# A change to a kernel

A Trainium2 kernel in raw Bass. Each change is traced through the code before it is run; then its result is given, and at the end why.

## The inputs

From the reference program:

~~~python
D_MODEL = 1024
BATCH = 1
SEQ = 128
DEPTH = 2
DEC_BATCH = 1
DEC_SEQ = 256
PAST_LEN = 128
GRID_W = 64
N_EVEN = (DEPTH + 1) // 2
N_ODD = DEPTH // 2
D_CONV = D_MODEL // 2
CONV_W = 3
MLA_HEADS = 8
NOPE_DIM = 64
ROPE_DIM = 32
V_DIM = (D_MODEL // 2) // MLA_HEADS
QK_DIM = NOPE_DIM + ROPE_DIM
Q_RANK = 3 * D_MODEL // 8
KV_RANK = D_MODEL // 4
AX_FREQS = ROPE_DIM // 4
ROPE_BASE = 10000.0
Q_BLOCK = 128
EV_SPLITS = [D_CONV, 2 * D_CONV, 3 * D_CONV, 3 * D_CONV + Q_RANK, 3 * D_CONV + Q_RANK + KV_RANK]
EV_IN = 3 * D_CONV + Q_RANK + KV_RANK + ROPE_DIM
EV_MIX = D_CONV + MLA_HEADS * V_DIM
CHUNK = 128
D_GM = D_MODEL
GM_GROUPS = 8
GM_CH = D_GM // GM_GROUPS
N_EXPERTS = 16
N_GROUPS = 4
EXP_PER_GROUP = N_EXPERTS // N_GROUPS
TOP_K = 2
D_EXPERT = D_MODEL // 4
EPS = 1e-6
kernel_name = "hybrid_flow_prefix_conv_mla_gmlp_moe"
_drawn_inputs = setup_inputs
def setup_inputs(seed: int = 0) -> dict:
    key = jax.random.key(seed)
    ks = iter(jax.random.split(key, 40))
    nrm = lambda shape, sc: jax.random.normal(next(ks), shape, jnp.float32) * sc
    D = D_MODEL
    return {
        "x_prompt": nrm((BATCH, SEQ, D), 1.0),
        "x_sample": nrm((DEC_BATCH, DEC_SEQ, D), 1.0),
        "cache_ckv": nrm((DEC_BATCH, N_EVEN, PAST_LEN, KV_RANK), 1.0),
        "cache_krope": nrm((DEC_BATCH, N_EVEN, PAST_LEN, ROPE_DIM), 1.0),
        "c": nrm((DEC_BATCH, D), 1.0),
        "c_ctx": nrm((D,), 1.0),
        "w_ada": nrm((DEPTH, D, 6 * D), 0.5 * D ** -0.5),
        "b_ada": nrm((DEPTH, 6 * D), 0.02),
        "g_mix": 1.0 + nrm((DEPTH, D), 0.02),
        "g_ffn": 1.0 + nrm((DEPTH, D), 0.02),
        "g_final": 1.0 + nrm((D,), 0.02),
        "ev_w_in": nrm((N_EVEN, D, EV_IN), D ** -0.5),
        "conv_w": nrm((N_EVEN, CONV_W, D_CONV), CONV_W ** -0.5),
        "q_norm_g": 1.0 + nrm((N_EVEN, Q_RANK), 0.02),
        "w_q_up": nrm((N_EVEN, Q_RANK, MLA_HEADS * QK_DIM), Q_RANK ** -0.5),
        "kv_norm_g": 1.0 + nrm((N_EVEN, KV_RANK), 0.02),
        "w_kv_up": nrm((N_EVEN, KV_RANK, MLA_HEADS * (NOPE_DIM + V_DIM)), KV_RANK ** -0.5),
        "ev_w_out": nrm((N_EVEN, EV_MIX, D), EV_MIX ** -0.5),
        "gm_w_in": nrm((N_ODD, D, 2 * D_GM), D ** -0.5),
        "gm_v_g": 1.0 + nrm((N_ODD, D_GM), 0.02),
        "gm_w_s": nrm((N_ODD, GM_GROUPS, CHUNK, CHUNK), CHUNK ** -0.5),
        "gm_b_s": 1.0 + nrm((N_ODD, GM_GROUPS, CHUNK), 0.02),
        "gm_w_out": nrm((N_ODD, D_GM, D), D_GM ** -0.5),
        "router_w": nrm((D, N_EXPERTS), D ** -0.5),
        "router_b": nrm((N_EXPERTS,), 0.01),
        "moe_w1": nrm((DEPTH, N_EXPERTS, D, D_EXPERT), D ** -0.5),
        "moe_w3": nrm((DEPTH, N_EXPERTS, D, D_EXPERT), D ** -0.5),
        "moe_w2": nrm((DEPTH, N_EXPERTS, D_EXPERT, D), D_EXPERT ** -0.5),
    }
def setup_inputs(seed=0):
    import zlib
    import numpy as np
    out = dict(_drawn_inputs(seed))
    spreads = {}
    factors = {'cache_krope': 3.249,
     'g_final': 2.916,
     'q_norm_g': 8.0,
     'kv_norm_g': 3.053,
     'gm_v_g': 2.997,
     'gm_b_s': 3.735}
    for name, (base, spread) in spreads.items():
        noise = np.random.default_rng([zlib.crc32(name.encode()), seed]).standard_normal(out[name].shape)
        drawn = base * np.exp(spread * noise) if base else spread * noise
        out[name] = __import__('jax').numpy.asarray(drawn.astype(out[name].dtype))
    for name, factor in factors.items():
        out[name] = (out[name] * factor).astype(out[name].dtype)
    return out
~~~

## The kernel

This version passes the check below. Parts that the changes do not touch are left out, as marked.

~~~python
from contextlib import ExitStack
import numpy as np
import concourse.bass as bass
from concourse import mybir
F32 = mybir.dt.float32
ALU = mybir.AluOpType
ACT = mybir.ActivationFunctionType
AX = mybir.AxisListType
P = 128
D = 1024
KD = D // P
TP, TS = 128, 256
T = TP + TS
NT = T // P
PAST = 128
NKEY = T + PAST
LAYERS = 2
# ... lines 18 to 20 left out
NQ, NKV = QR // P, KVR // P
NE, NG, EPG = 16, 4, 4
F = 256
EPS = 1e-6
SCALE = QK ** -0.5
SLOTS = 4
SLOT = 6144
ADA_COLS = 768
ADA_TILES = ADA_COLS // P
# ... lines 30 to 61 stand in the diff
RESIDUALS = ("mix_out", "moe_t")
def bank_of(key):
    return PRODUCT_AT[key] % BANKS, PRODUCT_AT[key] // BANKS
def takes(key):
    n = PRODUCT_AT[key]
    return sum(k[0] not in RESIDUALS for k in PRODUCTS[n % BANKS:n + 1:BANKS])
def residuals(key):
    return sum(k[0] in RESIDUALS for k in PRODUCTS[:PRODUCT_AT[key] + 1])
# ... lines 70 to 76 stand in the diff
        return ("v_up", NKEY // P - 1)
    if kind == "gm_in":
        return ("gm_v", NT - 1, i) if i < 2 else ("gm_u", 4 * (i - 2) + 3)
    return ("mix_out", 0 if kind == "ev_out" else 1, 4 * i + 3)
def build(nc, a, out):
    ctx = ExitStack()
    with ctx:
        def sb(name, shape):
            return ctx.enter_context(nc.sbuf_tensor(name, shape, F32))
        def sem(name):
            return ctx.enter_context(nc.semaphore(name))
        bank = [ctx.enter_context(nc.psum_tensor(f"bank{b}", [P, 512], F32)) for b in range(BANKS)]
        ring = sb("ring", [P, SLOTS, SLOT])
        xT = sb("xT", [P, KD, T])
# ... lines 91 to 95 left out
        cvec = sb("cvec", [P, KD, 2])
# ... lines 97 to 101 left out
        gains = sb("gains_sb", [P, 5, KD])
        mod = sb("mod", [P, LAYERS * 2, HALF_TILES, 2])
        gain1 = sb("gain1", [P, LAYERS * 2, KD, 2])
# ... lines 105 to 107 left out
        ident = sb("ident_sb", [P, P])
# ... lines 109 to 112 left out
        before = sb("before_sb", [P, EPG * EPG])
# ... lines 114 to 158 left out
        ada_row = sb("ada_row", [P, 2, 2 * P])
# ... lines 160 to 162 left out
        s_eq = sb("s_eq", [P, NT * NE])
        s_first = sb("s_first", [P, 2, NT])
# ... lines 165 to 170 stand in the diff
        h_slots = nc.dram_tensor("h_slots", [NE * P, D], F32).ap()
        y_slots = nc.dram_tensor("y_slots", [NE * P, D], F32).ap()
# ... lines 173 to 185 left out
        sm_sum = sb("sm_sum", [P, 2, 4])
        sm_inv = sb("sm_inv", [P, 2, 4])
        ring_full = [sem(f"ring_full{s}") for s in range(SLOTS)]
        full = [sem(f"bank_full{b}") for b in range(BANKS)]
        taken = [sem(f"bank_taken{b}") for b in range(BANKS)]
        s_c, s_consts, s_x, s_cache, s_odd = (sem(n) for n in ("c_in", "consts_in", "x_in", "cache_in", "odd_in"))
        s_zeroc, s_ones, s_csil = sem("silu_c_zeroed"), sem("constants_set"), sem("silu_c")
        s_mod = sem("mod_ready")
        s_sq, s_squ = sem("square_ready"), sem("square_used")
        s_norm, s_hs, s_hp = (sem(n) for n in ("norm_ready", "h_sample", "h_prompt"))
        s_qn, s_kn = sem("q_normed"), sem("kv_normed")
        s_qnope, s_qrope, s_krope, s_kropes = (sem(n) for n in ("q_nope", "q_rope", "k_rope_ready", "k_rope_spread"))
        s_even_key = sem("even_key")
# ... lines 199 to 204 stand in the diff
            return [sem(f"{name}{l}") for l in range(LAYERS)]
        s_expert = layered("expert_done")
# ... lines 207 to 213 left out
        s_back = [[sem(f"y_gathered{l}_{t}") for t in range(NT)] for l in range(LAYERS)]
        s_h = [[sem(f"h_loaded{l}_{b}") for b in range(2)] for l in range(LAYERS)]
        s_yst = [[sem(f"y_stored{l}_{b}") for b in range(2)] for l in range(LAYERS)]
        s_chain = sem("vector_step")
        s_achain = sem("scalar_step")
# ... lines 219 to 226 left out
        def rounds(eng, body):
            last = NE // SLOTS - 1
            body(0, True)
            with eng.Fori(1, last) as i:
                body(i, False)
            body(last, True)
        block = ctx.enter_context(nc.Block())
        @block.sync
        def _(sp):
            def wait_used(n):
                kind, i = CHUNKS[n - SLOTS]
                if kind == "moe":
                    sp.wait_ge(s_expert[i[0]], i[1] + 1)
# ... lines 240 to 248 stand in the diff
            def load_experts(l):
                base = CHUNK_AT[("moe", (l, 0))]
                for n in range(base, base + SLOTS):
                    load(n)
                with sp.Fori(0, NE // SLOTS - 1) as i:
                    for j in range(SLOTS):
                        s = (base + j) % SLOTS
                        sp.wait_ge(s_expert[l], i * SLOTS + (j + 1))
                        sp.dma_start(ring[:, s, :], a["moe"][l, i * SLOTS + (SLOTS + j)]).then_inc(ring_full[s], 16)
            for l in range(LAYERS):
                first = 0 if l == 0 else CHUNK_AT[("moe", (0, NE - 1))] + 1
# ... lines 260 to 263 left out
        def _(pool):
# ... lines 265 to 267 left out
            pool.memset(eps[:, :], EPS).then_inc(s_ones, 1)
            pool.memset(ones_b[:, :], 1.0).then_inc(s_ones, 1)
# ... lines 270 to 276 stand in the diff
            pool.wait_ge(s_zeroed, 16)
            def spread(l):
                for t in range(NT):
                    for c in range(2):
                        key = ("h_row", l, t, c)
                        pool.wait_ge(taken[bank_of(key)[0]], takes(key))
                    for c in range(2):
# ... lines 284 to 289 stand in the diff
                pool.dma_start(h_slot[:, j % 2, :], h_slots[bass.ds(i * (SLOTS * P) + j * P, P), :])\
                    .then_inc(s_h[l][j % 2], 16)
# ... lines 292 to 299 left out
            for l in range(LAYERS):
                pool.wait_ge(s_index, l + 1)
# ... lines 302 to 311 stand in the diff
            def step(ins):
                ins.then_inc(s_achain, 1)
                chain[0] += 1
                act.wait_ge(s_achain, chain[0])
            def product(*key):
                b, turn = bank_of(key)
                act.wait_ge(full[b], turn + 1)
                return bank[b]
            def take(ins, *key):
# ... lines 321 to 328 stand in the diff
            for tile, name in smalls:
                act.dma_start(tile[:], a[name]).then_inc(s_consts, 16)
            act.dma_start(ckvT[:, :, T:NKEY], a["cache_ckv"]).then_inc(s_cache, 16)
            act.wait_ge(s_c, 16)
            act.wait_ge(s_zeroc, 1)
            act.activation(csil[:, :, 0:2], cvec[:], ACT.Silu).then_inc(s_csil, 1)
            def squares(q):
                for k in range(KD):
                    if q == 0 and k == 0:
                        act.wait_ge(s_x, 16)
# ... lines 339 to 342 left out
                    act.activation(sq[:, k % 4, :], xT[:, k, :], ACT.Square).then_inc(s_sq, 1)
# ... lines 344 to 347 left out
            def modulate(q):
                act.wait_ge(s_mod, q + 1)
                for k in range(KD):
# ... lines 351 to 366 stand in the diff
            for j in range(NQ + NKV):
                wait_taken("ev_in", j)
                src = q_a[:, j, :] if j < NQ else ckvT[:, j - NQ, 0:T]
                if j == 4:
                    act.wait_ge(s_squ, squ_n[0] + 1)
                act.activation(sq[:, j % 4, :], src, ACT.Square).then_inc(s_sq, 1)
# ... lines 373 to 395 left out
            def exps(h):
# ... lines 397 to 401 left out
                for c, (ps, lo, hi, dst) in enumerate([(p0, 0, P, 0), (p0, P, 512, P), (p1, 0, 384, 512)]):
                    act.activation(probs[:, b, dst:dst + hi - lo], ps[:, lo:hi], ACT.Exp, bias=sm_neg[:, b, c:c + 1],
                                   scale=SCALE, accum_out=sm_sum[:, b, c:c + 1]).then_inc(s_exp, 1)
            for s in range(HEADS + 3):
                if s < HEADS:
                    exps(s)
                if 2 <= s < HEADS + 2:
# ... lines 409 to 411 left out
                    take(act.activation(probs_t[:, h % 2, 0:512], product("probs_t", h, 0)[:, :], ACT.Identity),
                         "probs_t", h, 0)
                if s >= 3:
# ... lines 415 to 420 stand in the diff
                        b = n % 2
# ... lines 422 to 424 left out
                        act.activation(hiddenT[:, b, :], bank[2 + b][:, 0:F], ACT.Identity).then_inc(s_dht[l], 1)
            def copy_h(l, i, e):
                b = e % 2
                act.wait_ge(s_turn0[l], i * SLOTS + (e + 1))
                act.activation(h_slotT[:, b, 0:512], bank[2][:, :], ACT.Identity).then_inc(s_copy0[l], 1)
# ... lines 430 to 432 left out
            def experts_routed(l):
# ... lines 434 to 436 left out
                def round_(i, static):
                    for j in range(SLOTS):
                        b = j % 2
                        last = static and i > 0
                        act.wait_ge(s_tr[l], i * SLOTS + (j + 1))
                        act.activation(hiddenT[:, b, :], bank[6 + b][:, 0:F], ACT.Identity).then_inc(s_ht[l], 1)
# ... lines 443 to 448 left out
                        act.activation(y_slot[:, b, 0:512], bank[4][:, :], ACT.Identity).then_inc(s_y0[l], 1)
                        act.wait_ge(s_y0[l], i * SLOTS + (j + 1))
                        act.wait_ge(s_y1[l], i * SLOTS + (j + 1))
                        act.dma_start(y_slots[bass.ds(i * (SLOTS * P) + j * P, P), :], y_slot[:, b, :])\
# ... lines 453 to 459 stand in the diff
                    act.activation(moe_out[:, t, :], moe_out[:, t, :], ACT.Identity, scale=weight[:, l, 0, t:t + 1])\
# ... lines 461 to 469 left out
            def moe(l):
# ... lines 471 to 473 left out
                    experts_routed(l)
# ... lines 475 to 496 stand in the diff
                         "gm_v", t, c)
            for j in range(KD):
                take(act.activation(uT[:, j, :], product("gm_u", j)[:, 0:T], ACT.Gelu), "gm_u", j)
                if j == 0:
                    wait_taken("gm_v", NT - 1, 1)
# ... lines 502 to 507 left out
            squares(3)
# ... lines 509 to 514 stand in the diff
            for k in range(KD):
# ... lines 516 to 519 left out
        def _(dve):
            chain = [0]
            def step(ins):
                ins.then_inc(s_chain, 1)
                chain[0] += 1
                dve.wait_ge(s_chain, chain[0])
            def product(*key):
                b, turn = bank_of(key)
                dve.wait_ge(full[b], turn + 1)
                return bank[b]
            def take(ins, *key):
                ins.then_inc(taken[bank_of(key)[0]], 1)
            def wait_taken(*key):
                dve.wait_ge(taken[bank_of(key)[0]], takes(key))
            def tt(o, x, y, op):
# ... lines 535 to 556 stand in the diff
            def normalised(q, k):
                tt(hT[:, k, :], xT[:, k, :], rstd[:, :], ALU.mult).then_inc(s_norm, 1)
            def modulated(q, k):
                dve.wait_ge(s_norm, q * KD + k + 1)
                dve.tensor_scalar(hT[:, k, TP:T], hT[:, k, TP:T], gain1[:, q, k, 1:2], mod[:, q, k, 1:2],
# ... lines 562 to 571 stand in the diff
                    for k in range(KD):
# ... lines 573 to 581 left out
            dve.wait_ge(s_x, 16)
# ... lines 583 to 585 left out
                take(dve.tensor_copy(dst, product("ev_in", j)[:, 0:T]), "ev_in", j)
# ... lines 587 to 617 left out
            for h in range(HEADS):
# ... lines 619 to 625 left out
                tt(qT[NOPE:QK, h, :], qT[NOPE:QK, h, :], rope_t[NOPE:QK, :], ALU.add).then_inc(s_qrope, 1)
# ... lines 627 to 630 left out
            def maxima(h):
# ... lines 632 to 635 left out
                step(dve.reduce_max(sm_max[:, b, 2:3], p1[:, 0:384], AX.X))
                dve.tensor_scalar(sm_neg[:, b, 0:3], sm_max[:, b, 0:3], -SCALE, None, ALU.mult).then_inc(s_max, 1)
            def normalise(h):
                b = h % 2
                dve.wait_ge(s_exp, 3 * h + 3)
                take(dve.reciprocal(sm_inv[:, b, 0:3], sm_sum[:, b, 0:3]), "score", h, 0)
                wait_taken("score", h, 0)
                for c, (lo, hi) in enumerate([(0, P), (P, 512), (512, 896)]):
                    ins = dve.tensor_scalar(probs[:, b, lo:hi], probs[:, b, lo:hi], sm_inv[:, b, c:c + 1], None, ALU.mult)
                take(ins, "score", h, 1)
            for s in range(HEADS + 2):
                if s < HEADS:
                    maxima(s)
                if 1 <= s <= HEADS:
                    normalise(s - 1)
                if s >= 2:
                    h = s - 2
# ... lines 653 to 658 stand in the diff
            def route(l):
                ps = product("logits", l)[:, 0:T].rearrange("p (t g e) -> p t e g", g=4, e=32)[:, :, 0:NE, :]
                take(dve.tensor_reduce(s_score[:, :].rearrange("p (t e) -> p t e", e=NE), ps, AX.X, ALU.add), "logits", l)
                wait_taken("logits", l)
                dve.tensor_scalar(s_sel[:, :], s_score[:, :], 1.0, None, ALU.mult).then_inc(s_logit, 1)
# ... lines 664 to 669 left out
                def ranks(score, groups, gt, ge, rank):
# ... lines 671 to 674 left out
                    first = before[:, :].rearrange("p (a i j) -> p a i j", a=1, j=4).to_broadcast([P, groups, 4, 4])
# ... lines 676 to 717 left out
            def experts_all(l):
# ... lines 719 to 722 left out
                with dve.Fori(0, NE // SLOTS) as i:
                    for j in range(SLOTS):
# ... lines 725 to 728 left out
                        for t in range(NT):
# ... lines 730 to 738 left out
                            for c in range(2):
                                ins = tt(moe_out[:, t, c * 512:c * 512 + 512], moe_out[:, t, c * 512:c * 512 + 512],
# ... lines 741 to 746 left out
            def gate(l, i, e):
                dve.wait_ge(s_silu[l], i * SLOTS + (e + 1))
                tt(hidden[:, e % 2, :], silu[:, e % 2, :], bank[e % 2][:, F:2 * F], ALU.mult).then_inc(s_hid[l], 1)
            def experts_routed(l):
# ... lines 751 to 753 left out
                def round_(i, static):
                    for j in range(SLOTS):
                        last = static and i > 0
# ... lines 757 to 761 left out
                        wait(dve, s_yst[l][j % 2], i * 32 + 16 * (j // 2))
# ... lines 763 to 769 stand in the diff
                        ALU.mult, ALU.add).then_inc(s_sum[l], 1)
# ... lines 771 to 773 left out
            def moe(l):
# ... lines 775 to 778 left out
                chain[0] = steps
# ... lines 780 to 797 stand in the diff
            for t in range(NT):
                stt(v_rows[:, t, :], v_rows[:, t, :], ss[:, 3 + t:4 + t], v_gain, ALU.mult, ALU.mult).then_inc(s_vn, 1)
            for g in range(KD):
# ... lines 801 to 805 left out
                tt(mixT[:, g, :], sg_t[:, g % 2, :], uT[:, g, :], ALU.mult).then_inc(s_sg, 1)
                dve.wait_ge(s_sg, g + 1)
# ... lines 808 to 813 stand in the diff
            for k in range(KD):
                stt(hT[:, k, :], xT[:, k, :], gains[:, 4, k:k + 1], rstd[:, :], ALU.mult, ALU.mult).then_inc(s_y, 1)
        @block.tensor
        def _(pe):
            def opened(*key):
                n = PRODUCT_AT[key]
                if n >= BANKS:
                    emptied(PRODUCTS[n - BANKS])
                return bank[n % BANKS]
            def emptied(key):
                if key[0] in RESIDUALS:
                    pe.wait_ge(s_res, residuals(key))
                else:
                    pe.wait_ge(taken[bank_of(key)[0]], takes(key))
            def closed(ins, *key):
                ins.then_inc(full[bank_of(key)[0]], 1)
            def weights(chunk, columns):
# ... lines 831 to 863 stand in the diff
                for k in range(tiles):
# ... lines 865 to 872 left out
            def norm(q):
# ... lines 874 to 878 left out
            def transposed(key, w, j, x, q=None):
# ... lines 880 to 884 left out
                closed(mm, *key)
# ... lines 886 to 892 stand in the diff
                ev_in(n)
            sq_at[0] = 0
            mean_squares(("q_norm",), NQ, 1)
# ... lines 896 to 920 left out
            def score(h):
# ... lines 922 to 930 left out
                mm = pe.matmul(ps[:, P:512], qT[0:QK, h, TP:TP + P], kT[0:QK, h, TP:NKEY], start=True, stop=True)
                closed(mm, "score", h, 0)
                ps = opened("score", h, 1)
                mm = pe.matmul(ps[:, 0:384], qT[0:QK, h, TP + P:T], kT[0:QK, h, TP:NKEY], start=True, stop=True)
                closed(mm, "score", h, 1)
            def turn(h):
                emptied(("score", h, 1))
                pr = probs[:, h % 2, :]
                tiles = [0] + [x for kt in range(3) for x in (1 + kt, 4 + kt)]
                for c, part in enumerate((tiles[:4], tiles[4:])):
                    ps = opened("probs_t", h, c)
                    for n, x in enumerate(part):
                        mm = pe.transpose(ps[:, n * P:n * P + P], pr[:, x * P:x * P + P], ident[:, :])
                    closed(mm, "probs_t", h, c)
            def attend(h):
# ... lines 946 to 956 left out
                closed(mm, "attend", h)
# ... lines 958 to 963 stand in the diff
                    attend(s - 2)
            def mix_out(l):
# ... lines 966 to 971 left out
            def dispatch(l):
# ... lines 973 to 983 left out
                for t in range(NT):
                    for c in range(2):
                        ps = opened("h_row", l, t, c)
# ... lines 987 to 992 stand in the diff
                pe.matmul(ps[:, 0:NT * NE], earlier_b[:, :], top_b[:, :], start=True, stop=False)
# ... lines 994 to 999 left out
            def experts_all(l):
                chunk = CHUNK_AT[("moe", (l, 0))]
                with pe.Fori(0, NE // SLOTS) as i:
                    def up(n, tiles):
                        j, t = n // NT, n % NT
                        s, turn = (chunk + j) % SLOTS, (chunk + j) // SLOTS
# ... lines 1006 to 1012 left out
                    def turned(n):
# ... lines 1014 to 1035 left out
            def down_matmuls(ps, b, s):
                for half in range(2):
                    for c in range(2):
                        at_ = KD * 2 * F + c * D + half * 512
# ... lines 1040 to 1042 left out
            def experts_routed(l):
# ... lines 1044 to 1055 left out
                def up(i, e, tiles):
                    s, turn = (chunk + e) % SLOTS, (chunk + e) // SLOTS
# ... lines 1058 to 1071 left out
                def round_(i, static):
                    for j in range(SLOTS):
                        b = j % 2
                        last = static and i > 0
# ... lines 1076 to 1087 left out
                        wait(pe, s_y0[l], i * SLOTS + j)
                        wait(pe, s_y1[l], i * SLOTS + j)
# ... lines 1090 to 1096 stand in the diff
                count = pe.value_load(most_i[0:1, l:l + 1], min_val=0, max_val=T)
                with pe.If(count < P + 1):
                    experts_routed(l)
# ... lines 1100 to 1111 stand in the diff
                    for t in range(NT):
# ... lines 1113 to 1130 stand in the diff
                        if c == 0 and t == 0:
                            normed(2, k)
# ... lines 1133 to 1138 left out
            for g in range(KD):
# ... lines 1140 to 1142 left out
                closed(mm, "spatial", g)
            pe.wait_ge(s_sg, KD)
# ... lines 1145 to 1150 stand in the diff
_LOADED = ("cvec", "xT", "b_ada", "gains", "conv_w", "qkv_g", "rope", "ident", "router_w", "router_b", "before", "expert_base", "earlier",
           "cache_ckv", "cache_krope", "v_gain", "b_s", "w_sT", "ada_w", "ev_in", "qkv", "ev_out", "gm_in", "gm_out", "moe")
# ... lines 1153 to 1160 left out
    o["xT"] = tiles_first(np.concatenate([x_prompt[0], x_sample[0]]).T)
    o["cvec"] = tiles_first(np.stack([c_ctx, c[0]], 1))
# ... lines 1163 to 1197 left out
    o["qkv"] = np.concatenate([tiles_first(q).reshape(P, -1), tiles_first(kv).reshape(P, -1)], 1)[None]
# ... lines 1199 to 1223 left out
~~~

## The check

Each version is built for the chip and then run in the instruction-level simulator with its race detector on. The run must end, and the outputs must be finite and agree with the reference within bounds. A version can fail by a data race, a semaphore race, a deadlock, NaN or inf, wrong values, a read of memory that it has not written, or a refusal by the build. The simulator fills memory that was never written with NaN and refuses most reads of bytes that still belong to an earlier tile.

## Change 1, to the kernel above

~~~diff
--- before.py
+++ after.py
@@ -30,32 +30,39 @@
 HALF_TILES = 3 * KD
 EV_TILES = 18
 EV_ORDER = (["qa"] * 3 + ["kv"] * 2 + ["rope"] + ["c", "v"] * 4 + ["b"] * 4)
-CHUNKS = ([("ada", (0, c)) for c in range(4)] + [("ev_in", c) for c in range(3)] + [("qkv", 0)]
-          + [("ev_out", c) for c in range(2)] + [("ada", (q, c)) for q in (1, 2) for c in range(4)]
-          + [("moe", (0, e)) for e in range(NE)]
-          + [("ada", (3, c)) for c in range(4)] + [("gm_in", c) for c in range(4)]
-          + [("gm_out", c) for c in range(2)] + [("moe", (1, e)) for e in range(NE)])
+CHUNKS = ([("ada", n) for n in range(3)] + [("ev_in", c) for c in range(3)] + [("qkv", 0)]
+          + [("ada", n) for n in range(3, 8)] + [("ev_out", c) for c in range(2)]
+          + [("ada", n) for n in range(8, 12)] + [("moe", (0, e)) for e in range(NE)]
+          + [("ada", n) for n in range(12, 15)] + [("gm_in", c) for c in range(4)]
+          + [("gm_out", c) for c in range(2)] + [("ada", 15)] + [("moe", (1, e)) for e in range(NE)])
 CHUNK_AT = {key: n for n, key in enumerate(CHUNKS)}
-def ada_products(q, first=0, last=4):
-    return [key for c in range(first, last + (last == 4))
-            for key in ([("ada_row", q, c)] if c < 4 else []) + ([("ada_t", q, c - 1)] if c > 0 else [])]
+def ada_products(turned, rows):
+    rows = [("ada_row", n) for n in rows]
+    turned = [("ada_t", n) for n in turned]
+    return [key for n in range(max(len(rows), len(turned))) for key in rows[n:n + 1] + turned[n:n + 1]]
+def attention_ada(s):
+    return [s + 1] if 2 <= s <= 6 else [], [s] if 3 <= s <= 7 else []
 def dispatch_products(l):
-    return ([("router", l), ("logits", l)] + [("h_row", l, t, c) for t in range(NT) for c in range(2)] + [("slots", l)])
+    return ([("router", l), ("logits", l)] + [("h_row", l, t, c) for t in range(NT) for c in range(2)]
+            + (ada_products([8], [9]) if l == 0 else []) + [("slots", l)])
 PRODUCTS = (
-    [("norm", 0)] + ada_products(0) + [("ev_in", n) for n in range(6)] + [("q_norm",), ("kv_norm",)]
-    + [("ev_in", n) for n in range(6, EV_TILES)]
+    [("norm", 0), ("ada_row", 0), ("ada_row", 1)] + ada_products([0, 1, 2], [2]) + [("ev_in", n) for n in range(6)]
+    + [("q_norm",), ("kv_norm",)] + [("ev_in", n) for n in range(6, EV_TILES)]
     + [("q_up", h) for h in range(HEADS)] + [("k_up", j) for j in range(HEADS // 2)]
     + [("v_up", t) for t in range(NKEY // P)]
     + [key for s in range(HEADS + 2)
        for key in ([("score", s, 0), ("score", s, 1)] if s < HEADS else [])
+       + [("ada_row", n) for n in attention_ada(s)[0]] + [("ada_t", n) for n in attention_ada(s)[1]]
        + ([("probs_t", s - 1, 0), ("probs_t", s - 1, 1)] if 1 <= s <= HEADS else [])
        + ([("attend", s - 2)] if s >= 2 else [])]
-    + [("mix_out", 0, d) for d in range(KD)] + [("norm", 1)] + ada_products(1)
-    + dispatch_products(0) + ada_products(2) + ada_products(3, 0, 3)
-    + [("moe_t", 0, d) for d in range(KD)] + [("norm", 2)] + [("ada_row", 3, 3), ("ada_t", 3, 2)]
-    + [("gm_v", t, 0) for t in range(NT)] + [("ada_t", 3, 3)] + [("gm_v", t, 1) for t in range(NT)]
+    + [("mix_out", 0, d) for d in range(KD)] + [("norm", 1), ("ada_row", 8)]
+    + dispatch_products(0) + ada_products([9, 10, 11], [10, 11])
+    + [("ada_row", 12)] + ada_products([12, 13, 14], [13, 14])
+    + [("moe_t", 0, d) for d in range(KD)] + [("norm", 2)]
+    + [("gm_v", t, c) for c in range(2) for t in range(NT)]
     + [("gm_u", j) for j in range(KD)] + [("spatial", g) for g in range(KD)]
     + [("mix_out", 1, d) for d in range(KD)] + [("norm", 3)] + dispatch_products(1)
+    + [("ada_row", 15), ("ada_t", 15)]
     + [("moe_t", 1, d) for d in range(KD)] + [("norm", 4)])
 PRODUCT_AT = {key: n for n, key in enumerate(PRODUCTS)}
 BANKS = 8
@@ -70,7 +77,7 @@
 def last_user(chunk):
     kind, i = chunk
     if kind == "ada":
-        return ("ada_row", i[0], i[1])
+        return ("ada_row", i)
     if kind == "ev_in":
         return ("ev_in", 6 * i + 5)
     if kind == "qkv":
@@ -165,6 +172,7 @@
         weight = sb("weight", [P, LAYERS, 2, NT])
         index = ctx.enter_context(nc.sbuf_tensor("index", [P, LAYERS, 2, NT], mybir.dt.uint32))
         most = sb("most", [P, 1])
+        scrap = sb("scrap", [1, 1])
         most_i = ctx.enter_context(nc.sbuf_tensor("most_i", [P, LAYERS], mybir.dt.int32))
         expert_base = sb("expert_base_sb", [P, NT * NE])
         earlier = sb("earlier_sb", [P, P])
@@ -199,6 +207,7 @@
         s_max, s_exp, s_prob = sem("neg_max"), sem("exp_done"), sem("probs_ready")
         s_res = sem("residual")
         s_vss, s_vrms, s_vn, s_sg = sem("v_squares"), sem("v_rms"), sem("v_normed"), sem("spatial_gated")
+        s_sent = sem("rows_sent")
         s_prefix, s_logit, s_rexp, s_weight = sem("prefix_ready"), sem("logits_summed"), sem("router_exp"), sem("weight_ready")
         s_comb, s_mask, s_index, s_zeroed = sem("combine_ready"), sem("mask_ready"), sem("index_ready"), sem("slots_zeroed")
         def layered(name):
@@ -240,9 +249,15 @@
                 else:
                     b, turn = bank_of(last_user((kind, i)))
                     sp.wait_ge(full[b], turn + 1)
+            sp.dma_start(cvec[:], a["cvec"]).then_inc(s_c, 16)
+            sp.dma_start(xT[:], a["xT"]).then_inc(s_x, 16)
             def load(n):
                 kind, i = CHUNKS[n]
-                src = a["ada_w"][i[0], i[1]] if kind == "ada" else a["moe"][i[0], i[1]] if kind == "moe" else a[kind][i]
+                if kind == "moe" and i[1] == 2:
+                    sp.wait_ge(s_sent, 2 * i[0] + 1)
+                if (kind, i) == ("gm_in", 0):
+                    sp.wait_ge(s_sent, 2)
+                src = a["ada_w"][i // 4, i % 4] if kind == "ada" else a["moe"][i[0], i[1]] if kind == "moe" else a[kind][i]
                 if n >= SLOTS:
                     wait_used(n)
                 sp.dma_start(ring[:, n % SLOTS, 0:src.shape[-1]], src).then_inc(ring_full[n % SLOTS], 16)
@@ -270,7 +285,7 @@
             pool.memset(u_pad, 0.0).then_inc(s_ones, 1)
             pool.memset(zero[:, :], 0.0).then_inc(s_ones, 1)
             pool.wait_ge(s_ones, 7)
-            b, turn = bank_of(("q_norm",))
+            b, turn = bank_of(("v_up", NKEY // P - 1))
             pool.wait_ge(full[b], turn + 1)
             pool.dma_start(h_slots.rearrange("(p e) (c d) -> p (e c) d", p=P, c=4),
                            zero[:, :].rearrange("p (a d) -> p a d", a=1).to_broadcast([P, NE * 4, D // 4])).then_inc(s_zeroed, 16)
@@ -284,6 +299,10 @@
                         pool.indirect_dma_start(h_slots, bass.IndirectOffsetOnAxis(ap=index[:, l, c, t:t + 1], axis=0),
                                                 h_rows[:, t, :], None).then_inc(s_spread[l], 16)
                 pool.wait_ge(s_spread[l], 16 * 2 * NT)
+            def sent(l, n):
+                if 2 * l + n > 0:
+                    pool.wait_ge(s_sent, 2 * l + n)
+                pool.memset(scrap[:, :], 0.0).then_inc(s_sent, 1)
             def fetch(l, i, e):
                 j = e % SLOTS
                 wait(pool, s_turn1[l], i * SLOTS + (j - 1))
@@ -302,10 +321,21 @@
                 count = pool.value_load(most_i[0:1, l:l + 1], min_val=0, max_val=T)
                 with pool.If(count < P + 1):
                     spread(l)
-                    rounds(pool, lambda i, static: [fetch(l, i, j) for j in range(SLOTS)])
+                    for j in range(2):
+                        fetch(l, 0, j)
+                    sent(l, 0)
+                    for j in range(2, SLOTS):
+                        fetch(l, 0, j)
+                    with pool.Fori(1, NE // SLOTS) as i:
+                        for j in range(SLOTS):
+                            fetch(l, i, j)
                     gather(l)
+                    sent(l, 1)
                     for t in range(NT):
                         pool.wait_ge(s_back[l][t], 32)
+                with pool.Else():
+                    sent(l, 0)
+                    sent(l, 1)
         @block.scalar
         def _(act):
             chain = [0]
@@ -321,8 +351,6 @@
                 ins.then_inc(taken[bank_of(key)[0]], 1)
             def wait_taken(*key):
                 act.wait_ge(taken[bank_of(key)[0]], takes(key))
-            act.dma_start(cvec[:], a["cvec"]).then_inc(s_c, 16)
-            act.dma_start(xT[:], a["xT"]).then_inc(s_x, 16)
             smalls = [(b_ada, "b_ada"), (gains, "gains"), (conv_w, "conv_w"), (qkv_g, "qkv_g"), (rope, "rope"),
                       (ident, "ident"), (router_w, "router_w"), (router_b, "router_b"), (before, "before"),
                       (expert_base, "expert_base"), (earlier, "earlier")]
@@ -351,16 +379,15 @@
                     act.wait_ge(s_norm, q * KD + k + 1)
                     act.activation(hT[:, k, 0:TP], hT[:, k, 0:TP], ACT.Identity, bias=mod[:, q, k, 0:1],
                                    scale=gain1[:, q, k, 0:1]).then_inc(s_hp, 1)
-            def ada(q, chunks=range(4)):
-                for c in chunks:
-                    if c >= 2:
-                        product("ada_t", q, c - 2)
-                    take(act.activation(ada_row[:, c % 2, :], product("ada_row", q, c)[:, 0:2 * P], ACT.Identity),
-                         "ada_row", q, c)
+            def ada(*chunks):
+                for n in chunks:
+                    if n >= 2:
+                        product("ada_t", n - 2)
+                    take(act.activation(ada_row[:, n % 2, :], product("ada_row", n)[:, 0:2 * P], ACT.Identity), "ada_row", n)
             squares(0)
             act.wait_ge(s_ones, 4)
             root(rstd[:, :], "norm", 0)
-            ada(0)
+            ada(0, 1, 2)
             act.wait_ge(s_consts, 16 * len(smalls))
             act.activation(earlier_b[:, :], earlier[:, :], ACT.Identity).then_inc(s_prefix, 1)
             modulate(0)
@@ -415,6 +442,7 @@
                     h = s - 3
                     take(act.activation(mixT[(h % 2) * VD:(h % 2) * VD + VD, 4 + h // 2, :],
                                         product("attend", h)[0:VD, 0:T], ACT.Identity), "attend", h)
+                ada(*attention_ada(s)[0])
             def experts_all(l):
                 with act.Fori(0, NE // SLOTS) as i:
                     for n in range(SLOTS * NT):
@@ -453,7 +481,7 @@
                             .then_inc(s_yst[l][b], 16)
                 rounds(act, round_)
                 if l == 0:
-                    ada(3, range(3))
+                    ada(12, 13, 14)
                 act.wait_ge(s_weight, 2 * l + 2)
                 for t in range(NT):
                     act.wait_ge(s_back[l][t], 32)
@@ -475,22 +503,21 @@
                 with act.Else():
                     experts_all(l)
                     if l == 0:
-                        ada(3, range(3))
+                        ada(12, 13, 14)
             squares(1)
             root(rstd[:, :], "norm", 1)
-            ada(1)
             modulate(1)
+            ada(8)
             product("mix_out", 0, KD - 1)
             act.dma_start(v_gain, a["v_gain"].to_broadcast([P, D])).then_inc(s_odd, 16)
             act.dma_start(b_s, a["b_s"].to_broadcast([P, KD, P])).then_inc(s_odd, 16)
             act.dma_start(w_sT, a["w_sT"]).then_inc(s_odd, 16)
             dispatch(0)
-            ada(2)
+            ada(9, 10, 11)
             moe(0)
             squares(2)
             root(rstd[:, :], "norm", 2)
             modulate(2)
-            ada(3, (3,))
             for c in range(2):
                 for t in range(NT):
                     take(act.activation(v_rows[:, t, c * 512:c * 512 + 512], product("gm_v", t, c)[:, :], ACT.Gelu),
@@ -509,6 +536,7 @@
             root(rstd[:, :], "norm", 3)
             modulate(3)
             dispatch(1)
+            ada(15)
             moe(1)
             squares(4)
             root(rstd[:, :], "norm", 4)
@@ -535,22 +563,20 @@
                 return dve.tensor_tensor(o, x, y, op)
             def stt(o, x, s, y, op0, op1):
                 return dve.scalar_tensor_tensor(out=o, in0=x, scalar=s, in1=y, op0=op0, op1=op1)
-            def ada(q, chunks=range(4)):
-                if q == 0:
-                    dve.wait_ge(s_consts, 16 * 11)
-                for c in chunks:
-                    at_ = c * ADA_TILES
-                    four, two = (product("ada_t", q, c)[:, n * P:n * P + P].rearrange("p (g s) -> p g s", s=32)[:, :, 0:2]
-                                 for n in range(2))
+            def ada(*chunks):
+                for n in chunks:
+                    q, at_ = n // 4, n % 4 * ADA_TILES
+                    four, two = (product("ada_t", n)[:, i * P:i * P + P].rearrange("p (g s) -> p g s", s=32)[:, :, 0:2]
+                                 for i in range(2))
                     bias = b_ada[:, q, at_:at_ + ADA_TILES].rearrange("p (n a) -> p n a", a=1).to_broadcast([P, ADA_TILES, 2])
                     tt(mod[:, q, at_:at_ + 4, :], four, bias[:, 0:4, :], ALU.add)
                     step(tt(mod[:, q, at_ + 4:at_ + 6, :], two[:, 0:2, :], bias[:, 4:6, :], ALU.add))
-                    take(tt(mod[:, q, at_ + 4:at_ + 6, :], two[:, 2:4, :], mod[:, q, at_ + 4:at_ + 6, :], ALU.add), "ada_t", q, c)
-                    wait_taken("ada_t", q, c)
-                if 3 in chunks:
-                    g = gains[:, q, :].rearrange("p (n a) -> p n a", a=1).to_broadcast([P, KD, 2])
-                    stt(gain1[:, q, :, :], mod[:, q, KD:2 * KD, :], 1.0, g, ALU.add, ALU.mult).then_inc(s_mod, 1)
-                    dve.wait_ge(s_mod, q + 1)
+                    take(tt(mod[:, q, at_ + 4:at_ + 6, :], two[:, 2:4, :], mod[:, q, at_ + 4:at_ + 6, :], ALU.add), "ada_t", n)
+                    wait_taken("ada_t", n)
+                    if n % 4 == 2:
+                        g = gains[:, q, :].rearrange("p (n a) -> p n a", a=1).to_broadcast([P, KD, 2])
+                        stt(gain1[:, q, :, :], mod[:, q, KD:2 * KD, :], 1.0, g, ALU.add, ALU.mult).then_inc(s_mod, 1)
+                        dve.wait_ge(s_mod, q + 1)
             def inverse(rms, *key):
                 wait_taken(*key)
                 step(dve.reciprocal(rms, rms))
@@ -562,10 +588,11 @@
                                   ALU.mult, ALU.add).then_inc(s_hs, 1)
             def norm(q):
                 inverse(rstd[:, :], "norm", q)
-                if q < 2:
+                if q == 0:
                     for k in range(KD):
                         normalised(q, k)
-                    ada(q)
+                    dve.wait_ge(s_consts, 16 * 11)
+                    ada(0, 1, 2)
                     for k in range(KD):
                         modulated(q, k)
                 else:
@@ -653,6 +680,7 @@
                     if h >= 2:
                         product("attend", h - 2)
                     take(dve.tensor_copy(probs_t[:, h % 2, 512:896], product("probs_t", h, 1)[:, 0:384]), "probs_t", h, 1)
+                ada(*attention_ada(s)[1])
             def mix_out(l):
                 for d in range(KD):
                     residual(l, 0, d, product("mix_out", l, d))
@@ -763,7 +791,7 @@
                         dve.tensor_copy(y_slot[:, j % 2, 512:D], bank[5][:, :]).then_inc(s_y1[l], 1)
                 rounds(dve, round_)
                 if l == 0:
-                    ada(3, range(2))
+                    ada(12, 13, 14)
                 for t in range(NT):
                     dve.wait_ge(s_scaled[l], t + 1)
                     stt(moe_out[:, t, :], second[:, t, :], weight[:, l, 1, t:t + 1], moe_out[:, t, :],
@@ -780,18 +808,17 @@
                 with dve.Else():
                     experts_all(l)
                     if l == 0:
-                        ada(3, range(2))
+                        ada(12, 13, 14)
             def moe_add(l):
                 for d in range(KD):
                     residual(l, 1, d, product("moe_t", l, d))
             mix_out(0)
             norm(1)
             dispatch(0)
-            ada(2)
+            ada(8, 9, 10, 11)
             moe(0)
             moe_add(0)
             norm(2)
-            ada(3, (2, 3))
             dve.wait_ge(s_odd, 48)
             dve.wait_ge(s_vrms, 1)
             step(dve.reciprocal(ss[:, 3:3 + NT], ss[:, 3:3 + NT]))
@@ -808,6 +835,7 @@
             mix_out(1)
             norm(3)
             dispatch(1)
+            ada(15)
             moe(1)
             moe_add(1)
             inverse(rstd[:, :], "norm", 4)
@@ -831,33 +859,31 @@
                 n = CHUNK_AT[chunk]
                 pe.wait_ge(ring_full[n % SLOTS], 16 * (n // SLOTS + 1))
                 return ring[:, n % SLOTS, 0:KD * columns].rearrange("p (k n) -> p k n", n=columns)
-            def ada_rows(q, c):
-                w = weights(("ada", (q, c)), ADA_COLS)
-                ps = opened("ada_row", q, c)
+            def ada_rows(n):
+                w = weights(("ada", n), ADA_COLS)
+                ps = opened("ada_row", n)
                 for k in range(KD):
                     for g in range(4):
                         pe.matmul(ps[32 * g:32 * g + 32, 0:P], csil[:, k, :], w[:, k, g * P:g * P + P],
                                   start=(k == 0), stop=(k == KD - 1))
-                for n in range(KD // 2):
+                for i in range(KD // 2):
                     for g in range(4):
-                        k, at_ = n + KD // 2 * (g // 2), (4 + g % 2) * P
+                        k, at_ = i + KD // 2 * (g // 2), (4 + g % 2) * P
                         mm = pe.matmul(ps[32 * g:32 * g + 32, P:2 * P], csil[:, k, :], w[:, k, at_:at_ + P],
-                                       start=(n == 0), stop=(n == KD // 2 - 1))
-                closed(mm, "ada_row", q, c)
-            def ada_turned(q, c):
-                emptied(("ada_row", q, c))
-                ps = opened("ada_t", q, c)
-                for n in range(2):
-                    mm = pe.transpose(ps[:, n * P:n * P + P], ada_row[:, c % 2, n * P:n * P + P], ident[:, :])
-                closed(mm, "ada_t", q, c)
-            def ada(q, last=4):
-                for c in range(last + (last == 4)):
-                    if c < 4:
-                        ada_rows(q, c)
-                    if q == 0 and c == 1:
-                        pe.wait_ge(s_consts, 16 * 11)
-                    if c > 0:
-                        ada_turned(q, c - 1)
+                                       start=(i == 0), stop=(i == KD // 2 - 1))
+                closed(mm, "ada_row", n)
+            def ada_turned(n):
+                emptied(("ada_row", n))
+                ps = opened("ada_t", n)
+                for i in range(2):
+                    mm = pe.transpose(ps[:, i * P:i * P + P], ada_row[:, n % 2, i * P:i * P + P], ident[:, :])
+                closed(mm, "ada_t", n)
+            def ada(turned, rows):
+                for n in range(max(len(rows), len(turned))):
+                    if n < len(rows):
+                        ada_rows(rows[n])
+                    if n < len(turned):
+                        ada_turned(turned[n])
             sq_n = [0]
             def mean_squares(key, tiles, n):
                 ps = opened(*key)
@@ -886,7 +912,10 @@
             pe.wait_ge(s_ones, 4)
             norm(0)
             pe.wait_ge(s_csil, 1)
-            ada(0)
+            ada_rows(0)
+            ada_rows(1)
+            pe.wait_ge(s_consts, 16 * 11)
+            ada([0, 1, 2], [2])
             def ev_in(n):
                 transposed(("ev_in", n), weights(("ev_in", n // 6), 768), n % 6, hT, 0 if n == 0 else None)
             for n in range(6):
@@ -958,6 +987,7 @@
             for s in range(HEADS + 2):
                 if s < HEADS:
                     score(s)
+                ada(attention_ada(s)[1], attention_ada(s)[0])
                 if 1 <= s <= HEADS:
                     turn(s - 1)
                 if s >= 2:
@@ -987,6 +1017,8 @@
                         for k in range(4):
                             mm = pe.transpose(ps[:, k * P:k * P + P], hT[:, 4 * c + k, t * P:t * P + P], ident[:, :])
                         closed(mm, "h_row", l, t, c)
+                if l == 0:
+                    ada([8], [9])
                 pe.wait_ge(s_mask, l + 1)
                 pe.wait_ge(s_prefix, 1)
                 ps = opened("slots", l)
@@ -1090,7 +1122,7 @@
                         down_matmuls(bank[4:6], b, (chunk + j) % SLOTS).then_inc(s_expert[l], 1)
                 rounds(pe, round_)
             def moe(l):
-                n = PRODUCT_AT[("ada_t", 2, 3)] if l == 0 else PRODUCT_AT[("slots", 1)]
+                n = PRODUCT_AT[("ada_t", 11 if l == 0 else 15)]
                 for key in PRODUCTS[n - BANKS + 1:n + 1]:
                     emptied(key)
                 pe.wait_ge(s_index, l + 1)
@@ -1100,12 +1132,14 @@
                     pe.wait_ge(s_y0[l], NE)
                     pe.wait_ge(s_y1[l], NE)
                     if l == 0:
-                        ada(3, 3)
+                        ada_rows(12)
+                        ada([12, 13, 14], [13, 14])
                     pe.wait_ge(s_sum[l], NT)
                 with pe.Else():
                     experts_all(l)
                     if l == 0:
-                        ada(3, 3)
+                        ada_rows(12)
+                        ada([12, 13, 14], [13, 14])
             def moe_add(l):
                 for d in range(KD):
                     ps = opened("moe_t", l, d)
@@ -1113,18 +1147,14 @@
                         mm = pe.transpose(ps[:, t * P:t * P + P], moe_out[:, t, d * P:d * P + P], ident[:, :])
                     closed(mm, "moe_t", l, d)
             norm(1)
-            ada(1)
+            ada_rows(8)
             dispatch(0)
-            ada(2)
+            ada([9, 10, 11], [10, 11])
             moe(0)
             moe_add(0)
             norm(2)
-            ada_rows(3, 3)
-            ada_turned(3, 2)
             for c in range(2):
                 w = weights(("gm_in", c), 512)
-                if c == 1:
-                    ada_turned(3, 3)
                 for t in range(NT):
                     ps = opened("gm_v", t, c)
                     for k in range(KD):
@@ -1145,6 +1175,8 @@
             mix_out(1)
             norm(3)
             dispatch(1)
+            ada_rows(15)
+            ada_turned(15)
             moe(1)
             moe_add(1)
             norm(4)
~~~

### Trace

1. The diff, in order.
 - `CHUNKS`, `PRODUCTS`, `ada_products`, `attention_ada`: ada chunks are numbered 0 to 15, and ada 3 to 7 move into the attention steps. Every bank number after `norm 0` may shift.
 - `last_user`: the ada key has one index.
 - `scrap` [1,1] and semaphore `s_sent` are new.
 - SP: loads of `cvec` and `xT` move here from ACT; the loads of expert 2 and of gm_in 0 wait on `s_sent`.
 - Pool: the zeroing DMA waits for the last `v_up`; `sent` is added, and the first round is split around `sent(l, 0)`.
 - ACT, DVE and PE: `ada` takes chunk numbers and is called in the prologue, attention, dispatch(0), moe(0), and after dispatch(1).
 - DVE `norm`: only q = 0 interleaves ada.
 - PE `moe`: the drain ends at `ada_t` 11 or 15.

2. Ring order. Chunks: ada 0-2 at 0-2, ev_in at 3-5, qkv 6, ada 3-7 at 7-11, ev_out 12-13, ada 8-11 at 14-17, moe 0 at 18-33, ada 12-14 at 34-36, gm_in 37-40, gm_out 41-42, ada 15 at 43, moe 1 at 44-59. Does PE consume in this order? It uses rows 0, 1, 2, ev_in, qkv, rows 3-7, ev_out, 8-11, experts, 12-14, gm_in, gm_out, 15, experts. It does. Load 16 waits for chunk 12, `mix_out` 0 d = 3, which precedes row 10 on PE. This closes.

3. `s_sent`. Can the wait for expert 2, `sp.wait_ge(s_sent, 2 * i[0] + 1)`, starve? For l = 0 it needs 1. Pool gives 1 after `spread(0)` and fetches 0 and 1, whose printed thresholds in `wait(pool, s_turn1[l], i * SLOTS + (j - 1))` are -1 and 0. Neither needs expert 2's weights. gm_in 0 needs 2, after `gather(0)`; chunks 34-36 are loaded ahead of it. Both branches add two, and Pool is the only incrementer, waiting for its own previous value before each `memset`. The scrap writes are thereby ordered. For l = 1 the wait is 3, reached after `spread(1)`. This closes.

4. Prologue. PRODUCTS gives norm 0, row 0 at 1, row 1 at 2, row 2 at 3, t0 at 4, t1 at 5, t2 at 6. PE runs `ada_rows(0)`, `ada_rows(1)`, then `ada([0, 1, 2], [2])`: row 2, t0, t1, t2. ACT copies row 2 into `ada_row` half 0 only after `product("ada_t", n - 2)`, so t0 has read it. `mod` for n = 1 and 2 covers tiles 6-17, so `gain1`, which needs 8-15, is formed after its inputs. `s_mod` steps at n = 2, 6, 10, 14, matching q + 1. The gates of q use chunk 4q + 3, finished on DVE before each `residual`: 3 and 7 in attention, 11 before moe(0), 15 before moe(1). This closes.

5. Attention indices. HEADS is 8 and NKEY is 512.
 - ev_in 0-5 at 7-12, q_norm 13, kv_norm 14, ev_in 6-17 at 15-26.
 - q_up 27-34, k_up 35-38, v_up 39-42.
 - s = 0: score 43, 44.
 - s = 1: score 45, 46, probs_t 0 at 47, 48.
 - s = 2: score 49, 50, row 3 at 51, probs_t 1 at 52, 53, attend 0 at 54.
 - s = 3: score 55, 56, row 4 at 57, t3 at 58, probs_t 2 at 59, 60, attend 1 at 61.
 - s = 4: score (4,0) at 62, score (4,1) at 63.

 PE's order in a step is `score(s)`, `ada(attention_ada(s)[1], attention_ada(s)[0])` with the row first, `turn`, `attend`; it agrees with the list.

6. With seven products in a step instead of five, whose bank does each score open? `opened` calls `emptied(PRODUCTS[n - BANKS])`, eight back.
 - score (2,1), 50, needs 42, the last v_up: before attention.
 - score (3,1), 56, needs 48, `probs_t` (0,1): taken by DVE in its step 2, after maxima(2), which needs only 49 and 50. It closes.
 - score (4,0), 62, needs 54, attend 0: taken by ACT in its step 3, which needs scores 3 and older products. It closes.
 - score (4,1), 63, needs 55, score (3,0). Bank 7 for both.

7. Who takes score (3,0)? The line is `take(dve.reciprocal(sm_inv[:, b, 0:3], sm_sum[:, b, 0:3]), "score", h, 0)` in `normalise(3)`. `takes` counts one take per product, so this is the only one: bank 7 holds 7, 15, 23, 31, 39, 47, 55, so PE needs `taken[7]` at 7.

 When does DVE run normalise(3)? The loop is `if s < HEADS: maxima(s)` and then `if 1 <= s <= HEADS: normalise(s - 1)`. At s = 4 it runs maxima(4) first. That function's last maximum is over `p1[:, 0:384]`, the width of the (h,1) score. The line binding `p1` is left out, but 384 columns of head h's second score bank are what PE writes under `opened("score", h, 1)`.

8. Can DVE get past maxima(4)? It needs `full[7]` raised for product 63, and PE raises it only after `opened("score", 4, 1)`, which waits for `taken[7]` to reach 7. That increment hangs on normalise(3), later in DVE's own program. The Trainium skill's TensorE page makes the VectorE queue strict FIFO, and matmuls start in program order, so neither engine can step round its wait. Could ACT release the bank? Its exps only add to `s_exp` in the printed lines, and a second take would break the `takes` count. The cycle is closed: PE waits for normalise(3), normalise(3) stands behind maxima(4), maxima(4) waits for PE.

9. Was this possible with five products a step? There score (s,1) reached back eight, past the whole previous step, into step s - 2, whose products DVE and ACT empty without the new score. The two extra ada products are what bring score (s-1,0) to distance eight.

10. Remaining places, briefly. `dispatch(0)`'s `ada([8], [9])` precedes slots in both lists. The tail lists `[("ada_row", 12)]`, then row 13, t12, row 14, t13, t14, as PE runs them. DVE's late calls `ada(8, 9, 10, 11)` take t8 after `dispatch(0)`, while PE's dispatch reaches the slots product at row 9, t8, slots, with no need of t8's bank that soon. Nothing there is met earlier.

11. Forecast. The step 8 cycle depends on no timing: at head 4 PE stops before the second score matmul and DVE before its maximum, on every schedule. The kernel should stop there, with PE and DVE waiting on each other for ever; no earlier fault shows in the printed lines.

Verdict before the run: it deadlocks (chance of passing: 3 in 100).

### Result

The version deadlocked.

~~~text
DeadlockException: Deadlock detected!
simulate(): machine quiescent with 17 timeline(s) still parked — deadlock:
  Core 0: PE waits for ACT, ACT waits for DVE, DVE waits for PE.
  The program has branches, so an instruction said to be still to come may never run.
  Core 0: PE is stuck at I-3631 (Matmult, kernel.py:963): bank_taken7 (Sem119) is 6 and must be >= 7. ACT I-673 (Activation, kernel.py:386) would add 1, but comes
~~~

## Trying a fix

Steps 7 and 8 found this. `bank_taken7` at 6 is product 55, score (3,0); line 963 is PE's matmul for score (4,1), product 63. ACT line 386 is row 6, product 71, merely a later take. Running `normalise(s - 1)` before `maxima(s)` frees the bank first, keeping the moved ada products.

~~~diff
--- before.py
+++ after.py
@@ -672,8 +672,8 @@
                 take(ins, "score", h, 1)
             for s in range(HEADS + 2):
+                if 1 <= s <= HEADS:
+                    normalise(s - 1)
                 if s < HEADS:
                     maxima(s)
-                if 1 <= s <= HEADS:
-                    normalise(s - 1)
                 if s >= 2:
                     h = s - 2
~~~

`normalise(3)` needs only the exponentials of head 3, which ACT issues before it waits for head 4, so PE gets its seventh take of bank 7. The same order serves heads 5 to 7, whose second scores also reach back to the previous head's first. The take counts stay the same and no space is added. The left-out waits in `maxima` and `exps`, and a later fault not yet reached, are the remaining risks. Chance of passing: 86 in 100.

The patched version passed the check.

The run confirms that taking score (3,0) before `maxima(4)` opens the bank; the patched version was not run on a chip. The patch cures the fault and keeps the change. It gives up DVE's maxima of one head overlapping ACT's exponentials of the head before. By the count of banks, fewer ada products in a step would also break this cycle, at the change's expense (not run). "is row 6, product 71" is likely, not shown: row 9, product 111, and row 12, product 119, also fit.

## Why change 1 failed

The deciding rule is the code's: eight banks are reused in order, with one take for each product outside `RESIDUALS`, so a product opens only when the one eight places earlier has been emptied. With five products a step, the second score reached back into step s - 2, which DVE and ACT empty without the new score. That distance, and no wait in the printed loop, protected the order of `maxima(s)` before `normalise(s - 1)`. A chip would hang too (not run): the waits are circular, and the Trainium skill's hang page names unsatisfiable semaphore waits.

The trace in hindsight. The forecast was right, and steps 6 to 8 decided it. The message settles step 8: the value, the need and the wait at the `score (h,1)` matmul are as counted there. It routes the cycle through ACT, where the trace names PE and DVE alone; the ACT line it quotes is a copy of an ada row, while the take that opens the bank is DVE's. Step 7 rested on the left-out binding of `p1`, and the message's DVE-on-PE wait agrees with it. The passing run showed no second fault. Steps 2 to 4 and 10 closed on lines that the patched version keeps.

To carry over. When products are inserted into a rotation of banks, find for each product the one exactly BANKS earlier, and check that the engine freeing it does so before it waits for the new product or for anything that depends on it.
